# A change to a kernel

A Trainium2 kernel in Tile. Each change is traced through the code before it is run; then its result is given, and at the end why.

## The reference

~~~python
import jax, jax.numpy as jnp
from jax import lax
import numpy as np
D_MODEL = 1024
BATCH = 1
SEQ = 512
DEPTH = 1
N_HEADS = 8
HEAD_DIM = 64
D_ATT = N_HEADS * HEAD_DIM
IDX_HEADS = 8
IDX_DIM = 32
TOPK_MAX = 256
Q_BLOCK = 128
D_RNN = 1024
RNN_BLOCKS = 16
RNN_BW = D_RNN // RNN_BLOCKS
CONV_W = 4
LRU_C = 8.0
D_FF = 2816
EPS = 1e-6
SPLITS = (D_ATT, HEAD_DIM, HEAD_DIM, IDX_HEADS * IDX_DIM, IDX_DIM, IDX_HEADS,
          D_RNN, D_RNN, D_MODEL, D_MODEL)
N_IN = sum(SPLITS)
kernel_name = "hybrid_dsa_rglru_macaron"
def rmsnorm(x, g):
    x32 = x.astype(jnp.float32)
    y = x32 * lax.rsqrt(jnp.mean(x32 * x32, axis=-1, keepdims=True) + EPS)
    return (y * g.astype(jnp.float32)).astype(x.dtype)
def swiglu(x, w_gate, w_up, w_down):
    return (jax.nn.silu(x @ w_gate) * (x @ w_up)) @ w_down
def split_columns(z):
    offsets = [int(o) for o in np.cumsum(SPLITS)[:-1]]
    return jnp.split(z, offsets, axis=-1)
def causal_dwconv(x, w, b):
    c = x.shape[-1]
    y = lax.conv_general_dilated(
        x, w[:, None, :], window_strides=(1,), padding=[(CONV_W - 1, 0)],
        dimension_numbers=("NWC", "WIO", "NWC"), feature_group_count=c)
    return y + b
def block_diag_linear(x, w, b):
    bsz, s, _ = x.shape
    xb = x.reshape(bsz, s, RNN_BLOCKS, RNN_BW)
    return jnp.einsum("bsni,nij->bsnj", xb, w).reshape(bsz, s, D_RNN) + b
def rg_lru(x, w_a, b_a, w_x, b_x, lam):
    r = jax.nn.sigmoid(block_diag_linear(x, w_a, b_a).astype(jnp.float32))
    i = jax.nn.sigmoid(block_diag_linear(x, w_x, b_x).astype(jnp.float32))
    log_a = -LRU_C * r * jax.nn.softplus(-lam.astype(jnp.float32))
    a = jnp.exp(log_a)
    u = jnp.sqrt(-jnp.expm1(2.0 * log_a)) * i * x.astype(jnp.float32)
    def combine(left, right):
        a1, b1 = left
        a2, b2 = right
        return a1 * a2, a2 * b1 + b2
    _, h = lax.associative_scan(combine, (a, u), axis=1)
    return h.astype(x.dtype)
def dsa_attention(q, k, v, qi, ki, wi):
    bsz, s = k.shape[0], k.shape[1]
    topk = min(TOPK_MAX, s // 4)
    nb = s // Q_BLOCK
    key_pos = jnp.arange(s)
    def to_blocks(t):
        return jnp.moveaxis(t.reshape((bsz, nb, Q_BLOCK) + t.shape[2:]), 1, 0)
    def one_block(args):
        q_b, qi_b, wi_b, start = args
        q_pos = start + jnp.arange(Q_BLOCK)
        causal = key_pos[None, :] <= q_pos[:, None]
        logits = jnp.einsum("bqhd,bsd->bqhs", qi_b.astype(jnp.float32),
                            ki.astype(jnp.float32)) * (IDX_DIM ** -0.5)
        score = jnp.einsum("bqhs,bqh->bqs", jax.nn.relu(logits), wi_b.astype(jnp.float32))
        score = jnp.where(causal[None], score, -jnp.inf)
        _, idx = lax.top_k(score, topk)
        valid = idx <= q_pos[None, :, None]
        k_sel = jax.vmap(lambda kk, ii: kk[ii])(k, idx)
        v_sel = jax.vmap(lambda vv, ii: vv[ii])(v, idx)
        sc = jnp.einsum("bqhd,bqkd->bqhk", q_b, k_sel).astype(jnp.float32) * (HEAD_DIM ** -0.5)
        sc = jnp.where(valid[:, :, None, :], sc, -jnp.inf)
        p = jax.nn.softmax(sc, axis=-1)
        return jnp.einsum("bqhk,bqkd->bqhd", p.astype(v.dtype), v_sel)
    starts = jnp.arange(nb) * Q_BLOCK
    out = lax.map(one_block, (to_blocks(q), to_blocks(qi), to_blocks(wi), starts))
    return jnp.moveaxis(out, 0, 1).reshape(bsz, s, N_HEADS * HEAD_DIM)
def hybrid_mixer(h, w_in, conv_w, conv_b, rg_wa, rg_ba, rg_wx, rg_bx, rg_lam,
                 w_att_proj, w_rnn_proj, w_out):
    bsz, s, _ = h.shape
    z = h @ w_in
    q, k, v, qi, ki, wi, xr, gr, ga_logit, gr_logit = split_columns(z)
    att = dsa_attention(q.reshape(bsz, s, N_HEADS, HEAD_DIM), k, v,
                        qi.reshape(bsz, s, IDX_HEADS, IDX_DIM), ki,
                        wi * (IDX_HEADS ** -0.5))
    xr = causal_dwconv(xr, conv_w, conv_b)
    rnn = rg_lru(xr, rg_wa, rg_ba, rg_wx, rg_bx, rg_lam) * jax.nn.gelu(gr)
    merged = (jax.nn.sigmoid(ga_logit) * (att @ w_att_proj)
              + jax.nn.sigmoid(gr_logit) * (rnn @ w_rnn_proj))
    return merged @ w_out
def setup_inputs(seed: int = 0) -> dict:
    key = jax.random.key(seed)
    ks = jax.random.split(key, 24)
    f32 = jnp.float32
    def w(k, shape, fan_in):
        return jax.random.normal(k, shape, f32) * (fan_in ** -0.5)
    def gain(k, shape):
        return 1.0 + 0.01 * jax.random.normal(k, shape, f32)
    u = jax.random.uniform(ks[13], (DEPTH, D_RNN), f32, minval=0.9, maxval=0.999)
    a0 = u ** (1.0 / LRU_C)
    lam = jnp.log(a0) - jnp.log1p(-a0)
    return {
        "x": jax.random.normal(ks[0], (BATCH, SEQ, D_MODEL), f32),
        "ffn1_norm": gain(ks[1], (DEPTH, D_MODEL)),
        "ffn1_wg": w(ks[2], (DEPTH, D_MODEL, D_FF), D_MODEL),
        "ffn1_wu": w(ks[3], (DEPTH, D_MODEL, D_FF), D_MODEL),
        "ffn1_wd": w(ks[4], (DEPTH, D_FF, D_MODEL), D_FF),
        "mix_norm": gain(ks[5], (DEPTH, D_MODEL)),
        "w_in": w(ks[6], (DEPTH, D_MODEL, N_IN), D_MODEL),
        "conv_w": w(ks[7], (DEPTH, CONV_W, D_RNN), CONV_W),
        "conv_b": 0.01 * jax.random.normal(ks[8], (DEPTH, D_RNN), f32),
        "rg_wa": w(ks[9], (DEPTH, RNN_BLOCKS, RNN_BW, RNN_BW), RNN_BW),
        "rg_ba": 0.01 * jax.random.normal(ks[10], (DEPTH, D_RNN), f32),
        "rg_wx": w(ks[11], (DEPTH, RNN_BLOCKS, RNN_BW, RNN_BW), RNN_BW),
        "rg_bx": 0.01 * jax.random.normal(ks[12], (DEPTH, D_RNN), f32),
        "rg_lam": lam,
        "w_att_proj": w(ks[14], (DEPTH, D_ATT, D_MODEL), D_ATT),
        "w_rnn_proj": w(ks[15], (DEPTH, D_RNN, D_MODEL), D_RNN),
        "w_out": w(ks[16], (DEPTH, D_MODEL, D_MODEL), D_MODEL),
        "ffn2_norm": gain(ks[17], (DEPTH, D_MODEL)),
        "ffn2_wg": w(ks[18], (DEPTH, D_MODEL, D_FF), D_MODEL),
        "ffn2_wu": w(ks[19], (DEPTH, D_MODEL, D_FF), D_MODEL),
        "ffn2_wd": w(ks[20], (DEPTH, D_FF, D_MODEL), D_FF),
        "final_norm": gain(ks[21], (D_MODEL,)),
    }
def reference(x, ffn1_norm, ffn1_wg, ffn1_wu, ffn1_wd, mix_norm, w_in, conv_w, conv_b,
              rg_wa, rg_ba, rg_wx, rg_bx, rg_lam, w_att_proj, w_rnn_proj, w_out,
              ffn2_norm, ffn2_wg, ffn2_wu, ffn2_wd, final_norm):
    for l in range(DEPTH):
        x = x + 0.5 * swiglu(rmsnorm(x, ffn1_norm[l]), ffn1_wg[l], ffn1_wu[l], ffn1_wd[l])
        x = x + hybrid_mixer(rmsnorm(x, mix_norm[l]), w_in[l], conv_w[l], conv_b[l],
                             rg_wa[l], rg_ba[l], rg_wx[l], rg_bx[l], rg_lam[l],
                             w_att_proj[l], w_rnn_proj[l], w_out[l])
        x = x + 0.5 * swiglu(rmsnorm(x, ffn2_norm[l]), ffn2_wg[l], ffn2_wu[l], ffn2_wd[l])
    return rmsnorm(x, final_norm)
_drawn_inputs = setup_inputs
def setup_inputs(seed=0):
    import zlib
    import numpy as np
    out = dict(_drawn_inputs(seed))
    spreads = {}
    factors = {'ffn1_norm': 8.0,
     'mix_norm': 7.183,
     'conv_b': 12.101,
     'rg_ba': 64.0,
     'rg_bx': 64.0,
     'ffn2_norm': 55.463,
     'final_norm': 30.109}
    for name, (base, spread) in spreads.items():
        noise = np.random.default_rng([zlib.crc32(name.encode()), seed]).standard_normal(out[name].shape)
        drawn = base * np.exp(spread * noise) if base else spread * noise
        out[name] = __import__('jax').numpy.asarray(drawn.astype(out[name].dtype))
    for name, factor in factors.items():
        out[name] = (out[name] * factor).astype(out[name].dtype)
    return out
~~~

## The kernel

This version passes the check below. Parts that the changes do not touch are left out, as marked.

~~~python
from contextlib import ExitStack
import numpy as np
import concourse.bass as bass
import concourse.tile as tile
from concourse import mybir
from concourse._compat import with_exitstack
from concourse.masks import make_identity
F32 = mybir.dt.float32
F32R = mybir.dt.float32r
AF = mybir.ActivationFunctionType
ALU = mybir.AluOpType
P = 128
# ... lines 13 to 51 left out
class Plan:
# ... lines 53 to 60 left out
    def seen(self, name, by):
        writer = self.writer.get(name)
        if writer is None:
# ... lines 64 to 100 left out
class Planned:
    TABLES = {"Exp": "exp", "Tanh": "exp", "Silu": "silu", "Sqrt": "sqrt", "Sigmoid": "sigmoid"}
# ... lines 103 to 144 left out
def hybrid_kernel(ctx, tc, xt, vec, w1u, w1d, wm, wki, wrg, watt, wrnn, wout, w2u, w2d, gf, out):
    nc = tc.nc
    plan = Plan()
    V, A = plan.engine("DVE", nc.vector), plan.engine("ACT", nc.scalar)
# ... lines 149 to 192 left out
    def wsplit(r, h, l):
        A.activation(h, r, AF.Copy)
# ... lines 195 to 210 left out
    def split(src, h, l):
        A.activation(h, src, AF.Copy)
        V.tensor_sub(l, src, f(h))
    def square(k, sq, E):
        if E is A:
# ... lines 216 to 226 left out
    def norm_tile(k, g, sums=True):
# ... lines 228 to 230 left out
        A.activation(yh, x[k], AF.Copy, scale=col(g, k))
# ... lines 232 to 235 left out
    def norm_steps(*sums, blocks=range(NQ)):
# ... lines 237 to 254 left out
        A.activation(rstd[:, blocks[0] * QB:(blocks[-1] + 1) * QB], pb, AF.Copy)
# ... lines 256 to 258 left out
    lo, hi = slice(0, HS), slice(HS, S)
# ... lines 260 to 277 left out
    def moving_operands(g):
        moving.update((n, []) for n in ("n11", "b21", "t2", "t1", "r", "q", "n22"))
# ... lines 280 to 283 left out
        def rounded(name, src, sign=1.0):
            o = held.pop(0) if len(held) else slot(F32R, "cm")
            moving[name].append(o)
            A.activation(o[:, lo], src, AF.Copy, scale=sign)
            return o, src
        def moved(name, src, soon=False):
# ... lines 290 to 293 left out
            A.activation(o[:, hi], src, AF.Copy, scale=-1.0)
# ... lines 295 to 297 left out
        for j in range(KD // 2):
# ... lines 299 to 313 left out
            moved("t1", a[:, hi], j == KD // 2 - 1)
# ... lines 315 to 320 left out
    def ffn_act(pg, pu):
        tg, tu = work("tg"), slot(F32, "h")
        V.tensor_mul(tg, pg, rstd)
        A.activation(tg, tg, AF.Silu)
# ... lines 325 to 337 left out
    def ffn_up(y, wu, n0, hs, g, waiting=(), given=(), ahead=None, blocks={}, wide=()):
# ... lines 339 to 341 left out
        ws = [W() for _ in range(count)]
        for w, o in enumerate(ws):
            o.j, o.blocks = w % 2, blocks.get(w)
            o.wide = range(1, 8) if o.blocks else wide
# ... lines 346 to 353 left out
        def prepare_direct():
# ... lines 355 to 357 left out
            A.activation(h, r, AF.Copy)
            yield
            V.tensor_sub(l, r, f(h))
        def results_direct(d):
            n, j = direct[d]
            if j == 0:
                gates.append(work("tg"))
                V.tensor_mul(gates[-1], sums[d], rstd)
                A.activation(gates[-1], gates[-1], AF.Silu)
# ... lines 367 to 381 left out
        def load():
            w = loaded[0]
            loaded[0] += 1
            o = ws[w]
# ... lines 386 to 399 left out
            Q.dma_start(o.a22, v[:, H:])
            yield
            G.dma_start(o.s1, v[:, H:], accum_op=ALU.add)
            G.dma_start(o.s3, u[:, :H], accum_op=ALU.add)
        stream = []
        for w in range(count):
            stream += [(1, w), (2, w)] + [(4, w - 1)] * (w > 0) + [(6, w)]
            stream += [(3, w - 1)] * (w > 0) + [(5, w), (7, w)]
        w = count - 1
        stream[-3:] = [(5, w), (7, w), (3, w - 1), (4, w), (3, w)]
        units = []
        def add_weights(i):
            p, w = stream[i] if i < len(stream) else (0, 0)
            o = ws[w]
            if o.blocks:
                return
            if p == 6:
                o.s2 = slot(F32, "s2")
                V.tensor_add(o.s2, o.s1, o.x[0])
            if p == 3 and 6 not in o.wide:
                o.s4 = slot(F32, "s4")
                V.tensor_add(o.s4, o.s2, o.x[1])
        def formed(i):
            return i < len(stream) and ws[stream[i][1]].blocks
        def fetch_pair(i):
            if formed(i) or formed(i + 1):
                r = pairs[i // 2] = raw.tile([P, WMAX], F32, tag="raw", name=nm("wr"))
                for n in range(2):
                    if formed(i + n):
                        p, b = stream[i + n][0], formed(i + n)
                        s_ = {1: b.a11, 2: b.a12, 3: b.s4, 4: b.a22, 5: b.s1, 6: b.s2, 7: b.s3}[p]
                        Q.dma_start(r[:, n * H:(n + 1) * H], s_)
        def prepare(i):
            if i < LEAD:
                add_weights(i)
            if i + 1 >= LEAD:
                add_weights(i + 1)
            p, w = stream[i]
            o = ws[w]
            even = i // 2 * 2
            if i % 2 == 0:
                units.append([wsp.tile([P, WMAX], F32R, tag=t, name=nm(t)) for t in ("wh", "wl")])
            if formed(even) and formed(even + 1):
                if i % 2 == 0:
                    wsplit(pairs.pop(i // 2), *units[-1])
                    fetch_pair(i + 2 * RAWS)
                return
            h, l = (t[:, i % 2 * H:(i % 2 + 1) * H] for t in units[i // 2])
            if formed(i):
                wsplit(pairs[i // 2][:, i % 2 * H:(i % 2 + 1) * H], h, l)
            else:
                wsplit({1: lambda: o.x[0], 2: lambda: o.x[1], 6: lambda: o.s2, 5: lambda: o.s1, 7: lambda: o.s3,
                        4: lambda: o.a22, 3: lambda: o.s4}[p](), h, l)
            if p == 6 and 6 in o.wide and not o.blocks:
                o.s4 = o.s2
                G.dma_start(o.s4, o.a12, accum_op=ALU.add)
            if i % 2:
                fetch_pair(even + 2 * RAWS)
        def products(i):
            p, w = stream[i]
            o = ws[w]
            if p == 1:
                o.beta = psum("mm")
            elif p == 2:
                o.p2 = psum("aux")
            elif p == 5:
                o.gamma = psum("aux")
            both = {2: lambda: o.p2, 5: lambda: o.gamma, 3: lambda: o.gamma}.get(p, lambda: o.beta)()
            acc_ = both[:, lo]
            h, l = (t[:, i % 2 * H:(i % 2 + 1) * H] for t in units[i // 2])
            starts, opens = p in (1, 2, 5), dict(skip_group_check=p not in (1, 2, 5))
            ms = moving[{1: "n11", 2: "b21", 6: "t2", 5: "t1", 7: "r", 4: "q", 3: "n22"}[p]]
            for j, m in enumerate(ms if p in o.wide else ()):
                T.matmul(both, h[:, j * P:(j + 1) * P], m, start=starts and j == 0, stop=False, **opens)
            for j, m in enumerate(ms):
                c = slice(j * P, (j + 1) * P)
                if p not in o.wide:
                    T.matmul(acc_, h[:, c], m[:, lo], start=starts and j == 0, stop=False, **opens)
                    T.matmul(acc_, h[:, c], m[:, hi], start=False, stop=False, **opens)
                T.matmul(acc_, l[:, c], m[:, lo], start=False, stop=j == KD // 2 - 1, **opens)
# ... lines 480 to 486 stand in the diff
            V.tensor_add(o, t[:, lo], t[:, hi])
        def results(p, o, first):
            if p == 1:
                o.t1, o.t2 = (work("tg"), work("tg")) if o.j == 0 else (awork("tu"), awork("tu"))
                if p in o.wide:
                    o.c = slot(F32, "c")
                    A.activation(o.c, o.beta, AF.Copy)
                else:
                    A.activation(o.t1[:, lo], o.beta[:, lo], AF.Copy)
            elif p == 2:
                if 1 in o.wide:
                    V.tensor_sub(o.c, o.p2, o.c)
                    joined(o.t1[:, lo], o.c)
                    return
                V.tensor_sub(o.t1[:, lo], o.p2[:, lo], o.t1[:, lo])
                if p in o.wide:
                    V.tensor_add(o.t1[:, lo], o.t1[:, lo], o.p2[:, hi])
            elif p == 6:
# ... lines 505 to 511 stand in the diff
                if 5 in o.wide:
                    V.tensor_add(o.t2[:, hi], o.t2[:, hi], o.gamma[:, hi])
                if o.j:
                    o.h2 = slot(F32, "h")
                    V.tensor_mul(o.h2[:, hi], o.t2[:, hi], first.t2[:, hi])
                else:
                    function(o.t2[:, hi], o)
            elif p == 4:
                if o.j:
                    V.tensor_mul(o.h2[:, lo], o.beta[:, lo], first.t2[:, lo])
                else:
                    A.activation(o.t2[:, lo], o.beta[:, lo], AF.Silu)
            elif p == 3:
                V.scalar_tensor_tensor(o.t1[:, hi], o.gamma[:, lo], -1.0, o.t1[:, hi], op0=ALU.mult, op1=ALU.subtract)
                if p in o.wide:
                    V.tensor_sub(o.t1[:, hi], o.t1[:, hi], o.gamma[:, hi])
                if o.j:
                    o.h1 = slot(F32, "h")
                    V.tensor_mul(o.h1, o.t1, first.t1)
                    hs.extend((o.h1, o.h2))
                else:
                    function(o.t1, o)
        def copies(p, o):
            if p == 1:
                o.t1, o.t2 = (work("tg"), work("tg")) if o.j == 0 else (awork("tu"), awork("tu"))
                o.c = slot(F32, "c")
                A.activation(o.c, o.beta, AF.Copy)
            elif p == 6:
                o.e = slot(F32, "e")
                A.activation(o.e, o.beta, AF.Copy)
            elif p == 7:
                o.g = slot(F32, "c")
                A.activation(o.g, o.beta, AF.Copy)
            elif p == 4:
                A.activation(o.t2[:, lo], o.beta[:, hi], AF.Copy)
        def reads(p, o, first):
            if p == 2:
                V.tensor_sub(o.c, o.p2, o.c)
                joined(o.t1[:, lo], o.c)
            elif p == 7:
                V.tensor_add(o.g, o.gamma, o.g)
                joined(o.t2[:, hi], o.g)
                if o.j:
                    o.h2 = slot(F32, "h")
                    V.tensor_mul(o.h2[:, hi], o.t2[:, hi], first.t2[:, hi])
                else:
                    function(o.t2[:, hi], o)
            elif p == 4:
                V.tensor_add(o.t2[:, lo], o.beta[:, lo], o.t2[:, lo])
                if o.j:
                    V.tensor_mul(o.h2[:, lo], o.t2[:, lo], first.t2[:, lo])
                else:
                    function(o.t2[:, lo], o)
            elif p == 3:
                V.tensor_add(o.e, o.gamma, o.e)
                V.scalar_tensor_tensor(o.t1[:, hi], o.e[:, lo], -1.0, o.e[:, hi], op0=ALU.mult, op1=ALU.subtract)
                if o.j:
                    o.h1 = slot(F32, "h")
                    V.tensor_mul(o.h1, o.t1, first.t1)
                    hs.extend((o.h1, o.h2))
                else:
                    function(o.t1, o)
        def step(i):
            ready = functions[:]
            functions.clear()
            p, w = stream[i - 1] if i else (0, 0)
            o, first = ws[w], ws[w - 1]
            if p and o.blocks:
                copies(p, o)
                if p in (2, 3):
                    reads(p, o, first)
            elif p:
                results(p, o, first)
            if i + LEAD < len(stream):
                prepare(i + LEAD)
# ... lines 587 to 593 stand in the diff
            together(prepare_direct(), prepare_direct())
            operands, norm = moving_operands(g), norm_steps(acc)
            for d, (n, j) in enumerate(direct):
                sums.append(psum(("aux", "mm")[n % 2]))
                if d == 1:
                    norm_rest(norm)
                    hs.extend(ffn_act(*p) for p in waiting)
                gemm(sums[d], split_[d], y, range(KD), last=False, upto=KD // 2)
                steps = [results_direct(d - 1)] if d else []
                if d + 2 < len(direct):
                    together(prepare_direct(), *steps)
                    fetch()
                else:
                    together(*steps)
                    for i in range(2):
                        prepare(2 * (d + 2 - len(direct)) + i)
                if d == 0:
                    for _ in range(3):
                        next(norm)
                if d in (4, 6):
                    load_ = load()
                if d >= 4:
                    next(load_, None)
                if d > 1:
                    next(operands, None)
                gemm(sums[d], split_[d], y, range(KD), first=False, since=KD // 2)
                if d > 1:
                    next(operands, None)
            for _ in operands:
                pass
            for i in range(len(stream)):
                products(i)
                if not i:
                    together(results_direct(len(direct) - 1))
                step(i)
                if i + LEAD < len(stream):
                    pass
                elif not ahead or i + LEAD - len(stream) < PLAIN - f0:
                    halve(hs, f0 + i + LEAD - len(stream))
                if ahead:
                    ahead(i - len(stream))
                if i % 14 == 12 and i // 14 < f0:
                    halve(hs, i // 14)
                if blocks and i % 2 == 0:
                    sums_until(SUMS_PART + (1 - SUMS_PART) * min(1.0, i / SUMS_STEPS))
                if i % 7 == 1 and loaded[0] < count - len(blocks):
                    load_ = load()
                next(load_, None)
            step(len(stream))
            assert not functions
    def halve(hs, n):
        if type(hs[n]) is not tuple:
            hh, hl = slot(F32R, "hh"), slot(F32R, "hl")
            split(hs[n], hh, hl)
            hs[n] = hh, hl
    class Down:
        pass
    def down_blocks(wd):
        part = lambda b, j: wd[b * (PAIRS // 2) + j // 2][:, j % 2 * S:(j % 2 + 1) * S]
        return [Blocks(*(part(b, j) for b in range(4))) for j in range(PAIRS)]
    def block_down(hs, wd, sums, blocks=None):
        d = Down()
        steps = [("D", 0, k) for k in range(PLAIN)] + [(p, j) for p in (1, 2, 5) for j in range(PAIRS)]
        for p in (6, 3):
            for j in range(PAIRS):
                steps += [(p, j)] + [("D", 1, (6, 3).index(p) * 2 + j // 3)] * (j in (2, 5))
        steps += [(7, j) for j in range(PAIRS)] + [("D", 1, k) for k in (4, 5)] + [(4, j) for j in range(PAIRS)]
        index = {s: i for i, s in enumerate(steps)}
        tasks = {}
        def task(i, *fs):
            tasks.setdefault(i, []).extend(fs)
        def block(b, j):
            i, half = b * (PAIRS // 2) + j // 2, j % 2 * S
            return wd[i][:, half:half + S]
        units, turned, ra, raws, s3, ones = {}, {}, {}, {}, {}, {}
        def source(i):
            if steps[i][0] == "D":
                _, h, k = steps[i]
                return wd[2 * PAIRS + h * (PLAIN // 2) + k // 2][:, k % 2 * S:(k % 2 + 1) * S]
            p, j = steps[i]
# ... lines 674 to 704 left out
        def operand(p, j, soon):
            def make():
# ... lines 707 to 709 left out
                A.activation(o[:, lo], src, AF.Copy, scale=sign)
# ... lines 711 to 714 left out
                else:
                    A.activation(o[:, hi], src, AF.Copy, scale=-1.0)
# ... lines 717 to 818 left out
    A.activation(warm, epst, AF.Silu)
# ... lines 820 to 851 left out
    ffn_up(y, w1u, 2, hs, V_G1, ((WP[0], WP[1]), (WP[2], pu)), AH[1:], d1.tasks_at, wide=WIDE1)
# ... lines 853 to 875 left out
        A.activation(e, z, AF.Exp, scale=-1.0)
# ... lines 877 to 907 left out
    def mixer_begin():
        if len(mixer_begun) < len(jobs):
# ... lines 910 to 912 left out
            if m == P:
                A.activation(h[:, :n * P], r[:, :n * P], AF.Copy)
            else:
                v = lambda t, w: t[:, :n * w].rearrange("p (k c) -> p k c", c=w)
                rv, hv = v(r, m), v(h, P)
                A.activation(hv[:, :, 0:m], rv, AF.Copy)
                A.activation(hv[:, :, m:64], rv[:, :, 0:64 - m], AF.Copy)
# ... lines 920 to 973 left out
    def norm_round(k, c):
# ... lines 975 to 978 left out
        A.activation(y[k][0][:, c], x[k][:, c], AF.Copy, scale=col(V_GM, k))
# ... lines 980 to 1026 left out
    def gate_weights(t):
# ... lines 1028 to 1032 left out
        A.activation(h, r, AF.Copy)
# ... lines 1034 to 1048 left out
    def due(item, slack=None):
        if item[0] is None:
# ... lines 1051 to 1060 left out
        if slack is not None and which != "PE" and plan.time[which] > now + slack * (1 + (which == "ACT") * AS):
# ... lines 1062 to 1139 left out
    def head(qb, half, j, out, before):
# ... lines 1141 to 1168 left out
        A.activation(pm[:, :nk], pm[:, :nk], AF.Copy, scale=st[:, 2:3])
# ... lines 1170 to 1182 left out
        A.activation(pth[:, :qb + 1, c], p3, AF.Copy)
# ... lines 1184 to 1198 left out
        lo = att("lo")
        A.activation(lo[0:64, :], po[64:128, :], AF.Copy)
# ... lines 1201 to 1233 left out
    def run_jobs():
        ws = mixer_ws
        mixer_fetch()
        mixer_fetch()
        for i, job in enumerate(jobs):
# ... lines 1239 to 1244 left out
            for k in range(n):
                if m == P:
                    mm3(ps, ws[i], slice(k * P, (k + 1) * P), ys[k], k == 0, k == n - 1)
                else:
                    if k:
                        T.matmul(ps[:m, :], ws[i][0][:, k * P:k * P + m], ys[k][1], start=False, stop=False)
                    T.matmul(ps[:64 + m, :], ws[i][0][:, k * P:k * P + 64 + m], ys[k][0], start=k == 0, stop=k == n - 1)
                    if not k:
                        T.matmul(ps[:m, :], ws[i][0][:, k * P:k * P + m], ys[k][1], start=False, stop=False)
# ... lines 1254 to 1267 left out
                if k == n - 1:
                    ws[i] = None
# ... lines 1270 to 1284 left out
    def index_key(ps):
# ... lines 1286 to 1295 left out
        for g in range(2):
            A.activation(KI[32 * g:32 * g + 32, :], kw[0:32, :], AF.Copy)
# ... lines 1298 to 1303 left out
    def index_query(t):
        def then(ps):
# ... lines 1306 to 1311 left out
            A.activation(qh, qf, AF.Copy)
# ... lines 1313 to 1324 left out
    def normalize():
# ... lines 1326 to 1328 left out
        for k in range(KD):
# ... lines 1330 to 1334 left out
            A.activation(h, t, AF.Copy)
# ... lines 1336 to 1339 left out
    def key_value(ps):
# ... lines 1341 to 1351 left out
        for o in (slice(0, 64), slice(64, 128)):
            A.activation(KH[o, :], kv[0:64, :], AF.Copy)
# ... lines 1354 to 1356 left out
        A.activation(vvv[:, :, 0:64], pvv, AF.Copy)
# ... lines 1358 to 1363 left out
    def query(t):
        def then(ps):
# ... lines 1366 to 1368 left out
            for j in range(2):
                A.activation(QS[2 * t + j][o[j], :], ps[o[j], :], AF.Copy, scale=-1.0)
# ... lines 1371 to 1381 left out
    def recurrent(t):
        def then(ps):
# ... lines 1384 to 1393 left out
            A.activation(xh, xc, AF.Copy)
# ... lines 1395 to 1444 left out
    def gelu_gate(t):
        def then(ps):
# ... lines 1447 to 1449 left out
            A.activation(ge, ps, AF.Copy)
# ... lines 1451 to 1466 left out
            for ge in rnn:
                yield waits("ACT", ge, slots=2)
                rh, rl = slot(F32R, "rh"), slot(F32R, "rl")
                A.activation(rh, ge, AF.Copy)
# ... lines 1471 to 1497 left out
    def merge_att(ps):
# ... lines 1499 to 1507 left out
        A.activation(mh, sg, AF.Copy)
# ... lines 1509 to 1527 left out
    def split_attention():
        while active or todo:
            yield waits("SP")
        for at in ATT:
            yield waits("ACT", at, slots=2)
            h, l = slot(F32R, "ath"), slot(F32R, "atl")
            A.activation(h, at, AF.Copy)
# ... lines 1535 to 1566 left out
    def turn(k):
# ... lines 1568 to 1573 left out
        for h in range(2):
            A.activation(xr[h][:, :, k * P:(k + 1) * P], ps[:, h * HS:(h + 1) * HS].rearrange("p (m c) -> p m c", m=2), AF.Copy)
# ... lines 1576 to 1624 left out
    def squares(m, half, ss, E=A):
        sq, r = work("sq"), rows(m, half)
        if E is A:
# ... lines 1628 to 1646 left out
    def scaled(m, E=Q):
        rs, o = norms[m][:, 0:1], [slot(F32, "o") for _ in range(2)]
        A.activation(o[0], rows(m, 0), AF.Copy, scale=rs)
# ... lines 1650 to 1663 left out
    ffn_up(y2, w2u, 0, hs, V_G2, ahead=tasks_at, blocks=BLOCKS2U, wide=WIDE)
# ... lines 1665 to 1739 left out
~~~

## The check

Each version is built for the chip and then run in the instruction-level simulator with its race detector on. The run must end, and the outputs must be finite and agree with the reference within bounds. A version can fail by a data race, a semaphore race, a deadlock, NaN or inf, wrong values, a read of memory that it has not written, or a refusal by the build. The simulator fills memory that was never written with NaN and refuses most reads of bytes that still belong to an earlier tile. Tile gives a tile its slot at its first write; tiles of one tag take their slots in the order in which the code first writes them, while other ready work may be reordered; a deadlock over slots is found when the kernel is built.

## Change 1, to the kernel above

~~~diff
--- before.py
+++ after.py
@@ -480,7 +480,7 @@
         functions = []
         def function(t, o):
             if o.wide:
-                functions.append(t)
+                functions.append((t, t, AF.Silu))
             else:
                 A.activation(t, t, AF.Silu)
         def joined(o, t):
@@ -505,7 +505,9 @@
                 if p in o.wide:
                     A.activation(o.t1[:, hi], o.beta[:, hi], AF.Copy)
                     V.tensor_add(o.beta[:, lo], o.beta[:, lo], o.t1[:, hi])
-                A.activation(o.t1[:, hi], o.beta[:, lo], AF.Copy)
+                    functions.append((o.t1[:, hi], o.beta[:, lo], AF.Copy))
+                else:
+                    A.activation(o.t1[:, hi], o.beta[:, lo], AF.Copy)
             elif p == 7:
                 A.activation(o.t2[:, hi], o.beta[:, lo], AF.Copy)
                 V.tensor_add(o.t2[:, hi], o.gamma[:, lo], o.t2[:, hi])
@@ -587,7 +589,7 @@
             if p and o.blocks and p not in (2, 3):
                 reads(p, o, first)
             for t in ready:
-                A.activation(t, t, AF.Silu)
+                A.activation(*t)
         with tc.manual_schedule(engines=ENGINES):
             for _ in range(len(raws), RAWS + len(raws)):
                 fetch()
~~~

### Trace

1. The diff has three hunks.
 - Hunk 1: `function` now queues the triple `(t, t, AF.Silu)`.
 - Hunk 2: in `results`, p == 6 with `p in o.wide`, the copy of PSUM `o.beta[:, lo]` (tag "mm") into SBUF `o.t1[:, hi]` is queued in `functions` instead of issued. The narrow case keeps the immediate copy.
 - Hunk 3: `step` drains with `A.activation(*t)`. No tag, shape or semaphore changes.

2. Are all queue entries of the new shape? The printed appenders are `function` and the p == 6 branch, and both give (destination, source, function). `A.activation(t, t, AF.Silu)` becomes the same call after unpacking. The final `assert not functions` looks only at the last step. There, stream item (3, w) either extends `hs` when `o.j` is 1 or queues as before, so the change adds nothing to it.

3. Is the copy legal for its engine? ScalarE reads PSUM and writes F32 SBUF, with the same operands as before. That closes legality.

4. When does a queued entry run? `step(i)` takes `ready = functions[:]`, clears the list, calls `results` for `stream[i - 1]`, then drains `ready` at its end. An entry queued by `results` in step(i) is therefore issued at the end of step(i+1). The main loop issues `products(i)` and then `step(i)`. With item 6 at index k, its results come in step(k+1) and the copy comes in step(k+2), after `products(k+2)`.

5. Who writes `o.beta` meanwhile? In `products`, p = 2 goes to `o.p2`, and p = 5 and 3 go to `o.gamma`. Everything else, namely 1, 6, 7 and 4, goes to `o.beta`. Items 7 and 4 accumulate with `start=False` into `both[:, lo]`. The copied value must be the sum after 1 and 6, before 7.

6. Middle trip, 0 < w < count-1. The stream is (1,w), (2,w), (4,w-1), (6,w), (3,w-1), (5,w), (7,w). With 6 at k, k+1 is (3,w-1), k+2 is (5,w) and k+3 is (7,w). The copy is issued after `products(k+2)`, which touches gamma, and before `products(k+3)`. The value is right here.

7. First trip, w = 0. The `* (w > 0)` terms vanish, leaving (1,0), (2,0), (6,0), (5,0), (7,0) at indices 0 to 4.
 - Index 3: `products(3)` does item 5, then `step(3)` runs results for 6. VectorE adds beta's halves into `beta[:, lo]` and the copy is queued.
 - Index 4: `products(4)` does item 7 and adds the r products into `beta[:, lo]`. Then `step(4)` drains the copy.
 The copy now reads P1 + P6 + P7 where the earlier code read P1 + P6.

8. Could the copy still get the old value? Tile tracks dependencies in the traced order, so the ScalarE read is ordered after the item 7 matmuls that precede it in the code. That excludes a race, and it fixes the wrong value. No cycle arises: the matmuls wait for the VectorE add, and the copy waits for the matmuls.

9. Last trip: `stream[-3:]` is replaced so that (6,w) is followed by (5,w), (7,w). The same shift hits there if that w has no `blocks`. Blocked ones go through `copies` and `reads` and never reach this branch.

10. Is the value used? For p == 3, `o.t1[:, hi]` becomes -gamma - t1[:, hi], then minus the gamma high half if 3 is wide. It is then gated by Silu (w = 0, o.j = 0) and multiplied into `h1`. The surplus P7 is an entire product over half the contraction blocks, not a rounding correction, so hidden activations over half the columns of that pair become wrong by order one and enter the down projection.

11. Does the branch run for w = 0? The contents of `WIDE1` and `WIDE` are left out. The first `ffn_up` call passes `wide=WIDE1` and no blocks, so w = 0 uses it directly. In the second, `loaded[0] < count - len(blocks)` stops loading after the unblocked groups, which fits w = 0 being loaded and using `WIDE`. The printed preparation `if p == 6 and 6 in o.wide and not o.blocks` serves just this unblocked wide-6 case. If neither tuple held 6, the change would have no effect.

12. Does `t1[:, hi]` meet a later conflict? The VectorE add in results 6 reads it before the copy writes it, and item 3 reads it several steps later. Both orders are kept.

13. Weighing: shapes, legality and slots hold, and the middle groups are right. For w = 0 the copy falls behind item 7's accumulation on every schedule. Finite, wrong values are the expected failure; the only reservation is the unseen contents of the wide tuples.

Verdict before the run: it gives wrong values (chance of passing: 7 in 100).

### Result

The version gave wrong values.

~~~text
output 0 (1, 512, 1024): relative error 5.082e-01 (under 2e-2 is asked for); farthest at (0, 479, 845): -76.47356414794922 for 35.03875732421875
~~~

## Trying a fix

Steps 7 and 9 found it: the queued copy reads `o.beta` after item 7 has accumulated there. That fits output 0's finite relative error 5.082e-01 and its farthest value, -76.47 for 35.04 at (0, 479, 845). A repair must issue the copy before `products` of item 7.

~~~diff
--- before.py
+++ after.py
@@ -585,4 +585,7 @@
             elif p:
                 results(p, o, first)
+                if p == 6 and stream[i + 1][0] == 7:
+                    while functions:
+                        A.activation(*functions.pop())
             if i + LEAD < len(stream):
                 prepare(i + LEAD)
~~~

In `step(i)` after item 6, `stream[i + 1]` is item 7 only on the first and last trips. There the queue holds just the new copy, which returns to its original place ahead of `prepare`. Middle trips stay deferred by one step, behind item 5's `products`, which leave `o.beta` alone. Index `i + 1` always exists, since 5 and 7 follow 6. No slot is added. The left-out scheduling helpers are the remaining risk, a small one. Chance of passing: 93 in 100.

The patched version passed the check.

The pass confirms that issuing the copy at once, where item 7 comes two places after item 6, removes the wrong values; it does not show whether the first group, the last or both were at fault. The patch cures the fault and gives up the deferral in those groups alone, while middle groups keep it. Nothing printed calls for another repair; the patched version was not run on a chip.

## Why change 1 failed

The code's issue order decides: a read queued in one step and issued in the next sees every product traced before it, and Tile's dependencies preserve that order. Before the change, the immediate copy inside `results` was issued before `products` of item 7, so it read the sum of items 1 and 6.

A chip would be harmed too (not run): by the Trainium skill's PSUM page, a matmul without `first_mm` adds where the written bit is set, so the ordered read returns the sum with item 7's products in it.

The trace in hindsight. Step 7 decided it, by running group 0 at indices 3 and 4; step 9 rightly extended it to an unblocked last group, and step 6 rightly cleared the middle ones. Step 11 rested on the left-out contents of `WIDE1` and `WIDE`. The failure, together with the pass of the patched version, which changes the order in the end groups alone, settles that the wide item 6 branch runs in at least one of them. Which `ffn_up` call contributed, and how much, stays open.

To carry over. When a read of a PSUM accumulator is queued for a later step, check that it is still issued before the next product that writes the values it reads, and do so separately for the first and last groups of an interleaved stream.
